# A change to a kernel

A Trainium2 kernel in raw Bass for eight cores. Each change is traced through the code before it is run; then its result is given, and at the end why.

## The inputs

From the reference program:

~~~python
D_MODEL = 2048
BATCH = 16
SEQ = 2048
DEPTH = 1
DEC_BATCH = 32
DEC_SEQ = 16
PAST_LEN = 2048
CHUNK = 64
Q_BLOCK = 128
HEAD_DIM = 128
SB_HEADS = 8
RET_HEADS = 8
SB_WIDTH = SB_HEADS * HEAD_DIM
RET_WIDTH = RET_HEADS * HEAD_DIM
MIX_WIDTH = SB_WIDTH + RET_WIDTH
IN_WIDTH = 4 * SB_WIDTH + 4 * RET_WIDTH
ROPE_BASE = 10000.0
EPS = 1e-6
def setup_inputs(seed: int = 0) -> dict:
    key = jax.random.key(seed)
    ks = jax.random.split(key, 11)
    f32 = jnp.float32
    nrm = jax.random.normal
    return {
        "x_prompt": nrm(ks[0], (BATCH, SEQ, D_MODEL), f32),
        "x_sample": nrm(ks[1], (DEC_BATCH, DEC_SEQ, D_MODEL), f32),
        "cache_sb_k": nrm(ks[2], (DEPTH, DEC_BATCH, PAST_LEN, SB_HEADS, HEAD_DIM), f32),
        "cache_sb_v": nrm(ks[3], (DEPTH, DEC_BATCH, PAST_LEN, SB_HEADS, HEAD_DIM), f32),
        "state_ret": nrm(ks[4], (DEPTH, DEC_BATCH, RET_HEADS, HEAD_DIM, HEAD_DIM), f32),
        "norm_pre": 1.0 + 0.05 * nrm(ks[5], (DEPTH, D_MODEL), f32),
        "w_in": nrm(ks[6], (DEPTH, D_MODEL, IN_WIDTH), f32) * (D_MODEL ** -0.5),
        "sb_head_norm": 1.0 + 0.05 * nrm(ks[7], (DEPTH, SB_WIDTH), f32),
        "ret_head_norm": 1.0 + 0.05 * nrm(ks[8], (DEPTH, RET_WIDTH), f32),
        "w_out": nrm(ks[9], (DEPTH, MIX_WIDTH, D_MODEL), f32) * (MIX_WIDTH ** -0.5),
        "norm_post": 1.0 + 0.05 * nrm(ks[10], (DEPTH, D_MODEL), f32),
    }
~~~

## The kernel

This version passes the check below. Parts that the changes do not touch are left out, as marked.

~~~python
import numpy as np
import concourse.bass as bass
import concourse.mybir as mybir
from concourse.bass_utils import run_bass_kernel_spmd
F32 = mybir.dt.float32
BF16 = mybir.dt.bfloat16
AF = mybir.ActivationFunctionType
ALU = mybir.AluOpType
D = 2048
NDC = 16
T = 2048
NTT = 16
NS = 64
# ... lines 14 to 22 left out
def _consts():
# ... lines 24 to 38 left out
    for h in range(NH):
# ... lines 40 to 45 left out
        ms = np.where(same, np.exp(lg[h] * np.abs((f64 % 16) - (p64 % 16))), 0.0)
# ... lines 47 to 53 left out
    half = 64
    inv = (10000.0 ** (-np.arange(half, dtype=np.float32) / half)).astype(np.float32)
    rope = np.zeros((NTT + 1, 128, 256), np.float32)
    for tt in range(NTT + 1):
# ... lines 58 to 72 left out
class Arena:
# ... lines 74 to 77 left out
    def alloc(self, free_shape, dtype):
# ... lines 79 to 82 left out
        nb = (n * esz + 31) // 32 * 32
# ... lines 84 to 94 left out
class Waiter:
    def __init__(self, h):
        self.h = h
        self.met = {}
    def wait_ge(self, sem, n):
# ... lines 100 to 106 stand in the diff
def schedule():
    cnt = {}
    steps = []
    emit = steps.append
    def up(name, by=1):
        cnt[name] = cnt.get(name, 0) + by
        return cnt[name]
    def at(name):
        return cnt.get(name, 0)
    queue = []
    slot_of, use_of = {}, {}
    def load_next(slot, after):
        if queue:
            key = queue.pop(0)
            slot_of[key] = slot
            if key[0] == "wo":
                emit(("woload", key[1], key[2], slot, after))
            else:
                use_of[key] = up(f"wuse{slot}")
# ... lines 126 to 131 stand in the diff
        if tt == 0:
            for t2 in range(nb - 1):
                emit(("xload", seq, t2))
# ... lines 135 to 143 stand in the diff
    q_at, kt_at, kv_at, gc_at, first_of, last_of, m_of = {}, {}, {}, {}, {}, {}, {}
    sbi, g_n = {}, {}
    def fm(seq, h, tb, kind, key):
        n = up("proj")
        parts = 4 if tb < 4 else 1
        for part in range(parts):
            emit(("fmmm", h, tb, kind, part, parts, n, wkey(key)))
            if part < parts - 1:
                yield 0.864, False
        i = sbi[seq, h, tb]
        if kind == "g":
# ... lines 155 to 161 stand in the diff
                free = sb_last.get(i - 2, 0)
            else:
                free = 0
            emit(("fmev", h, tb, kind, n, i, free))
        yield 0.864 if tb < 4 else 0.46, True
    sb_last = {}
    def inproj(seq, h, tb):
        key = ("sb", seq, h)
        free = last_of.get((seq, h - 2, 3) if tb == 0 else (seq, h - 1, 3), 0)
        if tb < 4:
            for u2 in range(2):
                n = up("proj")
                for part in range(8):
                    emit(("kvmm", tb, u2, part, n, wkey(key)))
                    if part < 7:
                        yield 0.437, False
                emit(("kvev", seq, h, tb, u2, n, up("stg"), free, at("ktr")))
                yield 0.437, True
            kv_at[seq, h, tb] = n
            yield from fm(seq, h, tb, "q", key)
            t = up("ktr")
            emit(("ktr", h, tb, t, n, free, at("trk")))
            kt_at[seq, h, tb] = t
            yield 0.23, True
            yield from fm(seq, h, tb, "g", key)
        else:
            yield from fm(seq, h, tb, "q", key)
            yield from fm(seq, h, tb, "k", key)
            k_n = at("proj")
            kt_at[seq, h, 4] = k_n
            yield from fm(seq, h, tb, "g", key)
            n = up("proj")
            emit(("skvmm", n, wkey(key)))
            emit(("skvev", h, n, up("stg")))
            kv_at[seq, h, 4] = n
            yield 1.75, True
            yield from skt(h, 0)
        if tb == 3:
            load_next(slot_of[key], ("proj", g_n[seq, h, tb]))
    kts_at = {}
    def skt(h, s):
        si = h * 4 + s
# ... lines 204 to 211 left out
    def retention(seq):
        ntiles = NTT + seq
        todo = [(h, tt) for h in range(NH) for tt in range(ntiles)]
        info = {}
        later = []
        def next_later():
# ... lines 218 to 234 stand in the diff
                U = up("U")
                sb = 0
                if tt < NTT - 1:
                    sb = up("sbf")
                    Sb[h, tt] = sb
                so = up("so") if tt == NTT - 1 else at("so")
                emit(("out", seq, h, tt, k, d["n"], U, Sb.get((h, tt - 1), 0), so, at("epd")))
                if tt % 4 == 3:
# ... lines 243 to 249 stand in the diff
                un = up("proj")
                emit(("souts", h, k, d["n"], un, sn, at("epd")))
# ... lines 252 to 260 stand in the diff
        Sb = {}
# ... lines 262 to 275 stand in the diff
                key = ("ret", seq, h)
                n = up("proj")
                info[i] = d = dict(h=h, tt=tt, k=k, n=n)
                if i + 1 < nst:
                    emit(("rope", todo[i + 1][1], k + 1, info[i - 1]["n"] if i else 0))
                if tt == 0:
                    emit(("masks", h, mask_k.get(h - 2, base)))
                if tt == ntiles - 1:
                    mask_k[h] = k
                if seq and tt == 6:
# ... lines 286 to 307 stand in the diff
                    gt = up("gate")
                    gate_at[h, tt // 4] = gt
                    w = 0.864 if tt < NTT else 0.12
                    for part in range(4):
# ... lines 312 to 327 stand in the diff
        sbs = [(h, I) for h in range(NH) for I in blocks_order(h)]
        for i, (h, I) in enumerate(sbs):
            sbi[seq, h, I] = at("sbi") + i
        cnt["sbi"] = at("sbi") + len(sbs)
        quota = RET_QUOTA[seq]
# ... lines 333 to 340 stand in the diff
            if I < 4:
                js = list(range(4 * I + 3, -1, -1))
# ... lines 343 to 351 left out
        def z(b):
            I, j, n = b["I"], b["j"], b["n"]
            if I < 4:
                b["diag"] = geom(I, j)[1]
                if b["diag"]:
                    b["nm"] = up("mask")
                emit(("z", b["h"], I, j, n, q_at[b["i"]], kt_at[seq, b["h"], j // 4], b["i"]))
                emit(("exp", I, j, n, b.get("nm", 0), r_read.get(n - 2, 0)))
            elif j == "new":
                b["diag"] = True
                b["nm"] = up("mask")
                emit(("z0", n, q_at[b["i"]], kt_at[seq, b["h"], 4], b["i"], b["h"]))
                emit(("exp0", n, b["nm"], r_read.get(n - 2, 0), b["h"]))
            else:
                b["diag"] = False
                si = b["h"] * 4 + j
                sz_at[si] = n
                emit(("zs", si, n, kts_at[si], b["i"]))
                emit(("exps", si, n))
# ... lines 371 to 383 left out
        def av(b):
# ... lines 385 to 398 left out
            if b["last"]:
                w = 512 if I < 4 else NS
                m = b["m"]
                while cdef:
                    ep()
                emit(("oev", m, n, w))
                if m < at("attn"):
# ... lines 406 to 427 stand in the diff
                if c is None:
                    return
                us -= c[0]
        def finish(gen, cur):
            us = 0.0
            while cur[0]:
                c = pull(gen)
                us += c[0] if c else 0.0
                if c is None or c[1]:
                    cur[0] = None
            return us
        cur = [None]
# ... lines 440 to 442 left out
        prev = None
        for si, (h, I) in enumerate(sbs):
            blks = plans[si]
            nxt = sbs[si + 1] if si + 1 < len(sbs) else None
            if (h, I) == (NH - 1, 3):
                for c in (2, 3) if seq == 0 else (2,):
                    emit(("wotail", seq, c, at("blk_av")))
            A = pre(inproj(seq, nxt[0], nxt[1])) if nxt else iter(())
# ... lines 451 to 483 stand in the diff
                        elif cur[0] == "B":
                            goA, goB = False, goB
                        if not goA and not goB:
                            break
                        if goA and (not goB or doneA * tb_ <= doneB * ta):
                            c = pull(A)
                            if c is None:
                                A_live = False
                            else:
                                doneA += c[0]
                                cur[0] = None if c[1] else "A"
                        else:
                            c = pull(ret)
                            if c is None:
                                B_live = False
# ... lines 499 to 515 stand in the diff
        av(prev)
        rt(3.0)
        while cdef:
            ep()
            rt(2.0)
    def out_projection(seq, mixed):
        ntiles = NTT + seq
        emit(("estart", seq, at("blk"), at("attn"), at("k"), at("ktr"), at("proj")))
        for tt in range(ntiles):
            A = norm_tile(1, tt) if mixed else iter(())
            w = 128 if tt < NTT else NS
            if tt == 0:
# ... lines 528 to 546 stand in the diff
    for h in range(NH):
        order += [("sb", 0, h), ("ret", 0, h)]
    order += [("wo", 0, 0), ("wo", 0, 1)]
    order += [("sb", 1, 0), ("ret", 1, 0)]
    for h in range(1, NH):
# ... lines 552 to 566 stand in the diff
        return mix(gen, norms(4))
    def mix(gen, other):
        acc = 0.0
        for c in gen:
            yield c
            acc += c[0]
            while c[1] and acc > 1.7:
                acc -= 1.7
                next(other, None)
        for _ in other:
            pass
# ... lines 578 to 585 stand in the diff
    emit(("s_start",))
    for si in range(2):
        emit(("cache", "k", si, 0))
        emit(("cache", "v", si, 0))
# ... lines 590 to 597 stand in the diff
    nc = bass.Bass("TRN2", target_bir_lowering=False)
    def di(n, s):
        return nc.dram_tensor(n, s, F32, kind="ExternalInput").ap()
    def do(n, s):
        return nc.dram_tensor(n, s, F32, kind="ExternalOutput").ap()
# ... lines 603 to 618 left out
    def S(name):
        if name not in sem:
            sem[name] = nc.alloc_semaphore(name)
        return sem[name]
# ... lines 623 to 630 left out
    axn = [[ar.alloc([D], BF16) for _ in range(2)], None]
# ... lines 632 to 653 left out
    tg = ar.alloc([512], F32)
# ... lines 655 to 663 left out
    ca = [ar.alloc([512], BF16) for _ in range(2)]
# ... lines 665 to 674 left out
    axn[1] = [ar.alloc([D], BF16) for _ in range(2)]
# ... lines 676 to 720 left out
    def proj(n):
        return PB[(n - 1) % 3]
    def proj_inc(n):
        return S(f"pd{(n - 1) % 3}")
    def proj_done(n):
        return (S(f"pd{(n - 1) % 3}"), (n - 1) // 3 + 1) if n > 0 else (S("pd0"), 0)
# ... lines 727 to 734 left out
        elif s[0] in ("norm", "kvmm", "skvmm", "fmmm", "qkv", "gate", "souts"):
# ... lines 736 to 740 left out
    def proj_free(n):
        name, count = freed[max(n, 0)]
        return S(name), count
# ... lines 744 to 752 left out
    ms_n, dms_n, g_prev = {}, {}, {}
# ... lines 754 to 757 left out
    for s in steps:
        kind = s[0]
        if kind == "masks":
# ... lines 761 to 770 stand in the diff
            xn_at[s[1], s[2]] = s[4]
        elif kind == "ms":
            ms_n[s[1]] = s[3]
            ms_prev[s[1]] = ms_n.get(s[1] - 1, 0)
# ... lines 775 to 791 left out
    def toks(tb):
        return (T, NS) if tb == 4 else (tb * 512, 512)
    def pe_program():
        pe = Waiter(nc.tensor)
        mm = nc.tensor.matmul
        pe.wait_ge(S("cb_ready"), 1)
# ... lines 798 to 804 stand in the diff
                    pe.wait_ge(S("xn_b"), a)
                pe.wait_ge(*proj_free(n - 3))
                bb = proj(n).bitcast(BF16)
                src = axn[seq][tt % 2]
# ... lines 809 to 812 left out
            elif kind == "kvmm":
                _, tb, u2, part, n, ws = s
                if part == 0:
                    pe.wait_ge(*w_ready(ws, 1))
                    pe.wait_ge(*w_ready(ws, 2))
                    pe.wait_ge(*proj_free(n - 3))
# ... lines 819 to 825 left out
            elif kind == "skvmm":
                _, n, ws = s
                pe.wait_ge(*proj_free(n - 3))
# ... lines 829 to 831 left out
            elif kind == "fmmm":
                _, h, tb, what, part, parts, n, ws = s
                ci = {"q": 0, "k": 1, "g": 3}[what]
                if part == 0:
                    pe.wait_ge(*w_ready(ws, ci))
                    pe.wait_ge(*proj_free(n - 3))
# ... lines 838 to 844 left out
            elif kind == "ktr":
                _, h, tb, t, n, free, trk = s
                pe.wait_ge(*proj_free(n))
# ... lines 848 to 860 left out
            elif kind == "z":
                _, h, I, j, n, q, t, i_ = s
                c0, _, _ = geom(I, j)
                pe.wait_ge(*proj_free(q))
# ... lines 865 to 868 left out
            elif kind == "z0":
                _, n, q, kn, i_, h = s
                pe.wait_ge(*proj_free(q))
                pe.wait_ge(*proj_free(kn))
# ... lines 873 to 875 left out
            elif kind == "zs":
                _, si, n, t, i_ = s
# ... lines 878 to 909 left out
            elif kind == "av":
# ... lines 911 to 913 left out
                pe.wait_ge(*proj_free(kv))
# ... lines 915 to 936 left out
            elif kind == "ms":
                _, m, w, n = s
                pe.wait_ge(S("sq_done"), m)
                pe.wait_ge(*proj_free(n - 3))
                mm(proj(n)[:, 0:w], onesd, csq[:, 0:w], start=True, stop=True).then_inc(proj_inc(n), 1)
            elif kind == "qkv":
                _, tt, part, n, ws = s
                w = 128 if tt < NTT else NS
                if part == 0:
                    for c in range(3):
                        pe.wait_ge(*w_ready(ws, c))
                    pe.wait_ge(*proj_free(n - 3))
# ... lines 949 to 953 left out
            elif kind == "gate":
                _, b, part, n, ws = s
                t0, w = toks(b)
                if part == 0:
                    pe.wait_ge(*w_ready(ws, 3))
                    pe.wait_ge(*proj_free(n - 3))
# ... lines 960 to 977 left out
            elif kind == "sc":
                _, h, tt, k, ok, U = s
# ... lines 980 to 984 left out
                pe.wait_ge(S("S_done"), U)
                mm(scb[0:w, 0:w], t[:, 2 * w:3 * w], t[:, 0:w], start=True, stop=True).then_inc(S("sc_done"), 1)
            elif kind == "out":
                _, seq, h, tt, k, n, U, sbr, so, e = s
# ... lines 989 to 991 left out
                pe.wait_ge(S("S_done"), U - 1)
# ... lines 993 to 998 left out
            elif kind == "souts":
# ... lines 1000 to 1011 left out
                pe.wait_ge(*proj_free(un - 3))
# ... lines 1013 to 1015 left out
            elif kind == "dms":
                _, w, e, n = s
                pe.wait_ge(S("dsq_done"), e)
                pe.wait_ge(*proj_free(n - 3))
                mm(proj(n)[:, 0:w], onesd, dsq[:, 0:w], start=True, stop=True).then_inc(proj_inc(n), 1)
# ... lines 1021 to 1041 left out
    def act_program():
        act = Waiter(nc.scalar)
        af = nc.scalar.activation
# ... lines 1045 to 1052 stand in the diff
                act.wait_ge(S(f"xa{seq}{tt % R}"), 16 * (tt // R + 1))
                act.wait_ge(S("xn_a"), a - 2)
                act.wait_ge(*proj_done(xn_at.get((seq, tt - 2), 0)))
                af(out=xn, in_=x, func=AF.Square, accum_out=st[:, 0:1]).then_inc(S("ssum"), 1)
                act.wait_ge(S("ssum"), a)
                af(out=st[:, 1:2], in_=st[:, 0:1], func=AF.Ln, scale=1.0 / D, bias=EPS).then_inc(S("sln"), 1)
                act.wait_ge(S("sln"), a)
                af(out=st[:, 2:3], in_=st[:, 1:2], func=AF.Exp, scale=-0.5).then_inc(S("rstd"), 1)
                act.wait_ge(S("rstd"), a)
                af(out=xn[:, 1024:2048], in_=x[:, 1024:2048], func=AF.Copy, scale=st[:, 2:3], bias=0.0).then_inc(S("xn_b"), 1)
# ... lines 1063 to 1067 left out
            elif kind == "skt":
                _, si, p, t, zprev, trk = s
# ... lines 1070 to 1085 stand in the diff
                    c0 = geom(I, j)[0]
                    src, e_, sp = pb[n % 2][:, c0:512], ce[:, c0:512], csp[n % 2][:, c0:512]
# ... lines 1088 to 1096 left out
                af(out=e_, in_=src, func=AF.Exp, bias=0.0).then_inc(S("e_done"), 1)
# ... lines 1098 to 1102 left out
                af(out=sp, in_=e_, func=AF.Ln, bias=1.0).then_inc(S("sp_done"), 1)
            elif kind in ("cum", "cum0", "cums"):
# ... lines 1105 to 1116 left out
                af(out=dst, in_=src, func=AF.Exp, bias=0.0).then_inc(S("a_done"), 1)
            elif kind == "sq":
                _, m, w = s
# ... lines 1120 to 1130 stand in the diff
                _, h, sn = s
                act.wait_ge(S("sin"), 16 * (h + 1))
                act.wait_ge(S("o_done"), sin_o[h])
                nc.scalar.copy(out=Sinb, in_=Sin32).then_inc(S("Sinb_done"), 1)
            elif kind == "dec":
                _, h, tt, k, dn, sn = s
                if tt < NTT:
                    q = qk[k % 4]
                    act.wait_ge(S("qk_done"), k)
                    act.wait_ge(S("tr_done"), k - 4)
                    act.wait_ge(S("u_done"), u_at.get(k - 5, 0))
# ... lines 1142 to 1157 stand in the diff
                act.wait_ge(S("tr_done"), k)
                act.wait_ge(S("o_done"), k - 3)
                nc.scalar.copy(out=qkT[k % 3][:, 0:3 * w], in_=trb[:, 0:3 * w]).then_inc(S("qkT_done"), 1)
            elif kind == "out":
                _, seq, h, tt, k, n, U, sbr, so, e = s
                if tt < NTT - 1:
                    act.wait_ge(S("S_done"), U)
                    act.wait_ge(S("o_done"), k)
                    nc.scalar.copy(out=Sbf[tt % 2], in_=S32[h % 2]).then_inc(S("Sbf_done"), 1)
            elif kind == "dsq":
                _, w, e, k = s
# ... lines 1169 to 1179 stand in the diff
                act.wait_ge(S("dep_done"), n_dep[s[1]])
                act.wait_ge(S("S_done"), n_U[s[1]])
# ... lines 1182 to 1187 left out
            elif kind == "emm":
                _, seq, tt, c, e = s
                w = 128 if tt < NTT else NS
                st = estat[0:w, ((e - 1) % 2) * 8:((e - 1) % 2) * 8 + 8]
# ... lines 1192 to 1197 left out
            elif kind == "merge":
                _, seq, tt, e = s
                w = 128 if tt < NTT else NS
                st = estat[0:w, ((e - 1) % 2) * 8:((e - 1) % 2) * 8 + 8]
                act.wait_ge(S("e_sum"), 3 * e)
                af(out=st[:, 6:7], in_=st[:, 4:5], func=AF.Ln, scale=1.0 / D, bias=EPS).then_inc(S("e_ln"), 1)
                act.wait_ge(S("e_ln"), e)
                af(out=st[:, 7:8], in_=st[:, 6:7], func=AF.Exp, scale=-0.5, bias=0.0).then_inc(S("e_rstd"), 1)
    def dve_program():
        dve = Waiter(nc.vector)
        v_ = nc.vector
        dve.wait_ge(S("consts"), 80)
# ... lines 1210 to 1223 stand in the diff
                v_.tensor_tensor(out=hT[:, half * 8:half * 8 + 8, tt * 128:tt * 128 + w], in0=src, in1=gb, op=ALU.mult
                                 ).then_inc(free_inc(n), 1)
            elif kind == "kvev":
                _, seq, h, tb, u2, n, stg, free, t = s
                bv = proj(n).rearrange("p (a b) -> p a b", a=2)
                dve.wait_ge(*proj_done(n))
                dve.wait_ge(S(f"stage{(stg - 1) % 2}"), 32 * ((stg - 1) // 2))
# ... lines 1231 to 1235 left out
            elif kind == "skvev":
                _, h, n, stg = s
                dve.wait_ge(*proj_done(n))
                dve.wait_ge(S(f"stage{(stg - 1) % 2}"), 32 * ((stg - 1) // 2))
                v_.tensor_copy(out=cstage[(stg - 1) % 2][0:NS, 0, :], in_=proj(n)[0:NS, 0:256])
                v_.tensor_copy(out=sq_v[h % 2][0:NS], in_=proj(n)[0:NS, 128:256]).then_inc(free_inc(n), 1)
            elif kind == "fmev":
                _, h, tb, what, n, i_, free = s
                w = toks(tb)[1]
                dve.wait_ge(*proj_done(n))
                if what == "q":
                    dve.wait_ge(S("z_done"), free)
                    v_.tensor_scalar(out=qTb[i_ % 2][:, 0:w], in0=proj(n)[:, 0:w], scalar1=QSCALE, scalar2=None, op0=ALU.mult
# ... lines 1249 to 1256 stand in the diff
                                 ).then_inc(free_inc(n), 1)
            elif kind == "oz":
# ... lines 1259 to 1265 left out
            elif kind == "exp":
                _, I, j, n, nm, r2 = s
                c0, diag, dcol = geom(I, j)
                if diag:
                    t = csp[n % 2][:, dcol:dcol + 128]
                    dve.wait_ge(S("sp_done"), n)
                    v_.tensor_tensor(out=t, in0=t, in1=mask, op=ALU.mult).then_inc(S("sp_mask"), 1)
            elif kind == "exp0":
# ... lines 1274 to 1276 left out
                v_.tensor_tensor(out=RN[0:NS], in0=csp[n % 2][0:NS, 0:NS], in1=smask, op=ALU.mult).then_inc(S("sp_mask"), 1)
# ... lines 1278 to 1305 left out
            elif kind == "am":
# ... lines 1307 to 1310 left out
                v_.tensor_tensor(out=t, in0=t, in1=mask, op=ALU.mult).then_inc(S("a_mask"), 1)
            elif kind == "am0":
                n = s[1]
                dve.wait_ge(S("a_done"), n)
                v_.tensor_tensor(out=ca[n % 2][0:NS, 0:NS], in0=ca[n % 2][0:NS, 0:NS], in1=smask, op=ALU.mult).then_inc(S("a_mask"), 1)
# ... lines 1316 to 1320 left out
            elif kind == "ep2":
                _, m, seq, h, I, gn, i_, n = s
# ... lines 1323 to 1326 left out
                v_.tensor_tensor(out=ctf[:, 0:w], in0=ctf[:, 0:w], in1=crr[:, 0:w], op=ALU.mult).then_inc(S("ctf2"), 1)
                dve.wait_ge(S("ctf2"), m)
                dve.wait_ge(*proj_free(csg_n[gn]))
                dve.wait_ge(S("ys"), 16 * (m - 1))
                v_.scalar_tensor_tensor(out=yst[:, 0:w], in0=ctf[:, 0:w], scalar=gsb[:, h:h + 1], in1=csg[i_ % 3][:, 0:w],
                                        op0=ALU.mult, op1=ALU.mult).then_inc(S("ep_done"), 1)
            elif kind == "rot":
# ... lines 1334 to 1337 left out
                dve.wait_ge(*proj_done(n))
                dve.wait_ge(S("u_done"), u_at.get(k - 5, 0))
                dve.wait_ge(*proj_done(un_at.get(k - 5, 0)))
                v_.tensor_copy(out=vt[k % 5][0:w], in_=proj(n)[0:w, 256:384])
                dve.wait_ge(S(f"rt{k % 2}"), 16 * ((k + 1) // 2))
                dve.wait_ge(S("qk_done"), k - 1)
                for u in range(2):
# ... lines 1345 to 1352 stand in the diff
            elif kind == "sc":
                _, h, tt, k, ok, U = s
# ... lines 1355 to 1359 left out
                v_.tensor_tensor(out=scm[k % 3][0:w, 0:w], in0=scb[0:w, 0:w], in1=m_, op=ALU.mult).then_inc(S("scm_done"), 1)
            elif kind == "out":
                _, seq, h, tt, k, n, U, sbr, so, e = s
                Sd = S32[h % 2]
                dve.wait_ge(S("u_done"), U)
# ... lines 1365 to 1371 left out
                else:
                    dve.wait_ge(S("S_done"), U - 1)
# ... lines 1374 to 1376 left out
            elif kind == "souts":
# ... lines 1378 to 1383 left out
                dve.wait_ge(*proj_done(un))
# ... lines 1385 to 1387 left out
            elif kind == "dep2":
                _, seq, h, b, e, gt, n = s
# ... lines 1390 to 1392 left out
                v_.tensor_tensor(out=dtf[:, 0:w], in0=dtf[:, 0:w], in1=drr[:, 0:w], op=ALU.mult).then_inc(S("dtf2"), 1)
                dve.wait_ge(S("dtf2"), e)
                dve.wait_ge(*proj_free(dsg_n[gt]))
                dve.wait_ge(S("ds"), 16 * (e - 1))
                v_.scalar_tensor_tensor(out=dyst[:, 0:w], in0=dtf[:, 0:w], scalar=gr[:, h:h + 1], in1=dsg[gt % 3][:, 0:w],
                                        op0=ALU.mult, op1=ALU.mult).then_inc(S("dep_done"), 1)
# ... lines 1399 to 1411 left out
            elif kind == "merge":
                _, seq, tt, e = s
                w = 128 if tt < NTT else NS
                st = estat[0:w, ((e - 1) % 2) * 8:((e - 1) % 2) * 8 + 8]
                dve.wait_ge(S("e_sq"), 4 * e)
                dve.wait_ge(S("e_rstd"), e - 2)
                v_.tensor_tensor(out=st[:, 4:5], in0=st[:, 0:1], in1=st[:, 1:2], op=ALU.add).then_inc(S("e_sum"), 1)
                v_.tensor_tensor(out=st[:, 5:6], in0=st[:, 2:3], in1=st[:, 3:4], op=ALU.add).then_inc(S("e_sum"), 1)
                dve.wait_ge(S("e_sum"), 3 * e - 1)
                v_.tensor_tensor(out=st[:, 4:5], in0=st[:, 4:5], in1=st[:, 5:6], op=ALU.add).then_inc(S("e_sum"), 1)
# ... lines 1422 to 1429 left out
    def pool_program():
        pool = Waiter(nc.gpsimd)
        g_ = nc.gpsimd
        def used(after):
            if after is None:
                return
            if after[0] == "proj":
                pool.wait_ge(*proj_done(after[1]))
            else:
                pool.wait_ge(S("e_mm"), after[1])
        for s in steps:
            kind = s[0]
            if kind == "wload":
                _, what, h, slot, after = s
                used(after)
                for c in (1, 2, 0, 3):
                    c0 = (c if what == "sb" else 4 + c) * 1024 + h * 128
                    g_.dma_start(out=wring[slot][:, :, c * 128:(c + 1) * 128], in_=wv[:, :, c0:c0 + 128]).then_inc(S(f"w{slot}{c}"), 16)
            elif kind == "woload":
                _, seq, c, slot, after = s
                used(after)
                g_.dma_start(out=wring[slot], in_=wov[:, :, c * 512:(c + 1) * 512]).then_inc(S(f"wo{c}"), 16)
            elif kind == "wotail":
                _, seq, c, nav = s
                if seq == 0:
                    pool.wait_ge(*proj_done(xn_at[0, NTT - 1]))
# ... lines 1456 to 1459 left out
            elif kind == "rot":
# ... lines 1461 to 1463 left out
                pool.wait_ge(*proj_free(n))
# ... lines 1465 to 1506 left out
    def sp_program():
# ... lines 1508 to 1520 left out
        for s in steps:
# ... lines 1522 to 1537 left out
            elif kind == "kvev":
                _, seq, h, tb, u2, n, stg, free, t = s
                r0 = (tb * 4 + u2 * 2) * 128
                st = cstage[(stg - 1) % 2]
# ... lines 1542 to 1545 left out
            elif kind == "skvev":
                _, h, n, stg = s
                st = cstage[(stg - 1) % 2]
# ... lines 1549 to 1551 left out
            elif kind == "ep2":
                _, m, seq, h, I, gn, i_, n = s
# ... lines 1554 to 1561 left out
            elif kind == "dep2":
                _, seq, h, b, e, gt, n = s
# ... lines 1564 to 1583 left out
            elif kind == "out":
                _, seq, h, tt, k, n, U, sbr, so, e = s
# ... lines 1586 to 1649 left out
    cb, cf, rope, _ = _consts()
# ... lines 1651 to 1689 left out
~~~

## The check

Each version is built for the chip and then run in the instruction-level simulator with its race detector on. The run must end, and the outputs must be finite and agree with the reference within bounds. A version can fail by a data race, a semaphore race, a deadlock, NaN or inf, wrong values, a read of memory that it has not written, or a refusal by the build. The simulator fills memory that was never written with NaN and refuses most reads of bytes that still belong to an earlier tile.

## Change 1, to the kernel above

~~~diff
--- before.py
+++ after.py
@@ -100,7 +100,7 @@
         if n > self.met.get(sem.name, 0):
             self.h.wait_ge(sem, n)
             self.met[sem.name] = n
-RET_QUOTA = ({0: 1, 1: 3, 2: 5, 3: 7}, {0: 1, 1: 3, 4: 4, 2: 4, 3: 5})
+RET_QUOTA = ({0: 0, 1: 2, 2: 5, 3: 9}, {0: 0, 1: 2, 4: 3, 2: 5, 3: 7})
 def geom(I, j):
     jj = j - 4 * I
     return (128 * jj if jj > 0 else 0), jj >= 0, 128 * jj
@@ -126,6 +126,26 @@
                 emit(("wload", key[0], key[2], slot, after))
     def wkey(key):
         return slot_of[key], use_of[key]
+    pend = []
+    def flush():
+        while pend:
+            emit(pend.pop(0))
+    def gate_steps(s):
+        flush()
+        emit(s + (1,))
+        pend.extend([s + (2,), s + (3,)])
+    def pull(gen):
+        c = next(gen, None)
+        if c is not None and c[0] > 0.0 and pend and pend[0][-1] < 9:
+            if fresh[0] == pend[0]:
+                emit(pend.pop(0))
+            fresh[0] = pend[0] if pend else None
+        return c
+    fresh = [None]
+    def drain(gen):
+        while pull(gen) is not None:
+            pass
+        flush()
     def norm_tile(seq, tt):
         ntiles = NTT + seq
         nb = len(A_RING[seq])
@@ -135,9 +155,11 @@
         if tt + nb - 1 < ntiles:
             emit(("xload", seq, tt + nb - 1))
         a = up("a")
+        emit(("nrm", seq, tt, a))
+        yield 0.0, True
         for half in range(2):
             n = up("proj")
-            emit(("norm", seq, tt, half, n, a, axn_at.get((seq, tt - 2, half), 0)))
+            emit(("norm", seq, tt, half, n, a))
             axn_at[seq, tt, half] = n
             yield 0.45, True
     axn_at = {}
@@ -155,7 +177,7 @@
             gt = up("cgate")
             gc_at[i] = gt
             g_n[seq, h, tb] = n
-            emit(("fmg", tb, n, gt, i, at("ep")))
+            gate_steps(("fmg", tb, n, gt, i))
         else:
             if kind == "q":
                 q_at[i] = n
@@ -218,17 +240,26 @@
             s = later.pop(0)
             if s[0] == "dms":
                 s = s + (up("proj"),)
-                later[0] = later[0] + s[-1:]
-                later[1] = later[1] + s[-1:]
+                for j in range(3):
+                    later[j] = later[j] + s[-1:]
                 emit(s)
                 s = later.pop(0)
             emit(s)
         base = at("k")
         nst = len(todo)
+        def sc_step(i):
+            if 0 <= i - 2 < nst:
+                d = info[i - 2]
+                emit(("sc", d["h"], d["tt"], d["k"], at("outk"), at("U")))
+        def dec_step(i):
+            if 0 <= i - 1 < nst:
+                d = info[i - 1]
+                d["dec"] = up("dec" if d["tt"] < NTT else "sdec")
+                emit(("dec", d["h"], d["tt"], d["k"], d["dec"], at("S4")))
         def out_step(i):
-            if not 0 <= i - 3 < nst:
-                return 0.0
-            d = info.pop(i - 3)
+            if not 0 <= i - 2 < nst:
+                return
+            d = info.pop(i - 2)
             cnt["outk"] = d["k"]
             h, tt, k = d["h"], d["tt"], d["k"]
             if tt < NTT:
@@ -243,7 +274,8 @@
                     e = up("epd")
                     emit(("dsq", 512, e, k))
                     later.append(("dms", 512, e))
-                    later.append(("dep1", 512, e))
+                    later.append(("dep1a", 512, e))
+                    later.append(("dep1b", 512, e))
                     later.append(("dep2", seq, h, tt // 4, e, gate_at[h, tt // 4]))
             else:
                 sn = up("S4")
@@ -252,9 +284,9 @@
                 e = up("epd")
                 emit(("dsq", NS, e, k))
                 later.append(("dms", NS, e))
-                later.append(("dep1", NS, e))
+                later.append(("dep1a", NS, e))
+                later.append(("dep1b", NS, e))
                 later.append(("dep2", seq, h, 4, e, gate_at[h, 4]))
-            return 0.3
         cnt["k"] = base + nst
         gate_at = {}
         mask_k = {}
@@ -262,14 +294,12 @@
         if seq:
             emit(("e_end",))
         emit(("rope", todo[0][1], base + 1, 0))
-        for i in range(nst + 3):
+        for i in range(nst + 2):
             if 0 <= i - 2 < nst:
                 d = info[i - 2]
                 cnt["trk"] = d["k"]
                 emit(("tr", d["tt"], d["k"], d["dec"], at("ktr")))
                 yield 0.17, True
-            if later:
-                next_later()
             if i < nst:
                 h, tt = todo[i]
                 k = base + i + 1
@@ -286,22 +316,31 @@
                     emit(("sin", h, at("S4")))
                 for part in range(4):
                     emit(("qkv", tt, part, n, wkey(key)))
-                    c = 0.65
+                    if part == 0 and later:
+                        next_later()
+                    if part == 1:
+                        sc_step(i)
+                        if later:
+                            next_later()
                     if part == 2:
-                        c += out_step(i)
+                        dec_step(i)
+                        if later:
+                            next_later()
                     if part < 3:
-                        yield c, False
+                        yield 0.67, False
+                out_step(i)
                 emit(("rot", h, tt, k, n))
-                yield 0.65, True
+                yield 0.95, True
             else:
-                if later:
+                while later:
                     next_later()
-                yield out_step(i), True
+                sc_step(i)
+                dec_step(i)
+                yield 0.1, True
+                out_step(i)
             if 0 <= i - 1 < nst:
                 d = info[i - 1]
                 h, tt = d["h"], d["tt"]
-                d["dec"] = up("dec" if tt < NTT else "sdec")
-                emit(("dec", h, tt, d["k"], d["dec"], at("S4")))
                 key = ("ret", seq, h)
                 if tt % 4 == 0:
                     n = up("proj")
@@ -312,16 +351,10 @@
                         emit(("gate", tt // 4, part, n, wkey(key)))
                         if part < 3:
                             yield w, False
-                    emit(("dg", tt // 4, n, gt))
+                    gate_steps(("dg", tt // 4, n, gt))
                     yield w, True
                 if tt == ntiles - 1:
                     load_next(slot_of[key], ("proj", n if tt % 4 == 0 else d["n"]))
-            if 0 <= i - 2 < nst:
-                d = info[i - 2]
-                emit(("sc", d["h"], d["tt"], d["k"], at("outk"), at("U")))
-                yield 0.06, True
-            if later:
-                next_later()
         while later:
             next_later()
     def run_attention(seq, ret, blocks_order, pre):
@@ -333,8 +366,7 @@
         cdef = []
         state = dict(prev=None)
         debt = [0.0, 0.0]
-        for _ in pre(inproj(seq, 0, 0)):
-            pass
+        drain(pre(inproj(seq, 0, 0)))
         def block_list(h, I):
             m = up("attn")
             i = sbi[seq, h, I]
@@ -406,22 +438,21 @@
                     emit(("oz", m + 1))
                 cdef.append(("sq", m, w))
                 cdef.append(("ms", m, w))
-                cdef.append(("ep1", m, w))
+                cdef.append(("ep1a", m, w))
+                cdef.append(("ep1b", m, w))
                 cdef.append(("ep2", m, seq, b["h"], I, gc_at[b["i"]], b["i"]))
         ms_at = {}
         def ep():
             s = cdef.pop(0)
             if s[0] == "ms":
                 ms_at[s[1]] = up("proj")
-            if s[0] in ("ms", "ep1", "ep2"):
+            if s[0] in ("ms", "ep1a", "ep1b", "ep2"):
                 s = s + (ms_at[s[1]],)
             emit(s)
             if s[0] == "ms":
                 ep()
             if s[0] == "ep2":
                 up("ep")
-        def pull(gen):
-            return next(gen, None)
         def rt(us):
             while us > 0:
                 c = pull(ret)
@@ -451,33 +482,21 @@
             ca = (4.4 if nxt[1] == 4 else 14.1) if nxt else 0.0
             cb_ = quota[I] * 3.915 if h + I > 0 else 0.0
             cb_ += debt[0]
-            wts = [(512 - geom(I, b["j"])[0]) / 512 + 0.35 if I < 4 else 1.0 for b in blks]
-            tot = sum(wts)
             L = len(blks)
             doneA = doneB = 0.0
             A_live = nxt is not None
             B_live = True
-            cw = 0.0
             for bi, b in enumerate(blks):
                 nb = blks[bi + 1] if bi + 1 < L else (plans[si + 1][0] if nxt else None)
-                if bi == L - 1 and A_live:
-                    if cur[0] == "B":
-                        doneB += finish(ret, cur)
-                    for c in A:
-                        pass
-                    A_live = False
-                    cur[0] = None
-                if nb is not None:
-                    z(nb)
                 sk = skt(h, bi + 1) if I == 4 and bi + 1 <= 3 else None
-                for halfslot in range(2):
-                    cw += wts[bi] / 2
-                    tb_ = cb_ * cw / tot
-                    ta = max(ca * min(1.0, cw / (tot - wts[-1])), 0.01)
+                for seg, share in enumerate((0.4, 0.7, 1.0)):
+                    done = (bi + share) / L
+                    tb_ = cb_ * done
+                    ta = max(ca * min(1.0, done * L / (L - 0.6)), 0.01)
                     if sk is not None:
                         pull(sk)
                     while True:
-                        goA = A_live and doneA < ta and not (bi == 0 and halfslot == 0 and seq + si > 0)
+                        goA = A_live and doneA < ta and not (bi == 0 and seg == 0 and seq + si > 0)
                         goB = B_live and doneB < tb_
                         if cur[0] == "A":
                             goA, goB = goA, False
@@ -499,17 +518,25 @@
                             else:
                                 doneB += c[0]
                                 cur[0] = None if c[1] else "B"
-                    if sk is not None:
+                    if sk is not None and seg == 0:
                         pull(sk)
-                    if cdef:
-                        ep()
-                    if halfslot == 0:
+                    if seg == 0:
+                        if bi == L - 1 and A_live:
+                            if cur[0] == "B":
+                                doneB += finish(ret, cur)
+                            drain(A)
+                            A_live = False
+                            cur[0] = None
+                        if nb is not None:
+                            z(nb)
+                    if seg == 1:
                         cum(b)
                         if prev is not None:
                             av(prev)
+                    if cdef:
+                        ep()
                 if sk is not None:
-                    for c in sk:
-                        pass
+                    drain(sk)
                 prev = b
             debt[0] = cb_ - doneB
         finish(ret, cur)
@@ -528,19 +555,17 @@
                 emit(("exload", seq, tt, at("e") + 1))
             if tt + 1 < ntiles:
                 emit(("yload", seq, tt + 1))
+            next(A, None)
             e = up("e")
             for c in range(4):
                 emit(("emm", seq, tt, c, e))
-                if c in (0, 1):
+                if c in (1, 2):
                     next(A, None)
-            for _ in A:
-                pass
             emit(("merge", seq, tt, e))
             if tt + 1 < ntiles:
                 emit(("exload", seq, tt + 1, e + 1))
         if mixed:
-            for _ in norm_tile(1, NTT):
-                pass
+            drain(norm_tile(1, NTT))
     def plain(gen):
         return gen
     order = []
@@ -552,15 +577,15 @@
         order += [("sb", 1, h), ("ret", 1, h)]
     order += [("wo", 1, 0), ("wo", 1, 1), ("wo", 1, 3)]
     queue.extend(order)
-    for slot in range(3):
-        load_next(slot, None)
+    load_next(0, None)
     todo = [norm_tile(0, tt) for tt in range(NTT)]
     def norms(k):
         for _ in range(k):
             if todo:
                 yield from todo.pop(0)
-    for _ in norms(4):
-        pass
+    drain(norms(4))
+    load_next(1, None)
+    load_next(2, None)
     def with_norms(gen):
         if not todo:
             return gen
@@ -578,8 +603,7 @@
     ret0 = retention(0)
     run_attention(0, ret0, lambda h: (0, 1, 2, 3), with_norms)
     emit(("yload", 0, 0))
-    for _ in ret0:
-        pass
+    drain(ret0)
     out_projection(0, True)
     for slot in (slot_of["wo", 0, 0], slot_of["wo", 0, 1]):
         load_next(slot, ("e", 4 * at("e")))
@@ -590,8 +614,7 @@
     ret1 = retention(1)
     run_attention(1, ret1, lambda h: (0, 1, 4, 2, 3) if h else (0, 1, 2, 4, 3), plain)
     emit(("yload", 1, 0))
-    for _ in ret1:
-        pass
+    drain(ret1)
     out_projection(1, False)
     return steps
 def build():
@@ -761,10 +784,10 @@
             uses[s[1] % 2] += 1
         elif kind == "sc":
             cfd_use[s[3]] = uses[s[1] % 2]
-        elif kind == "fmg":
+        elif kind == "fmg" and s[-1] == 1:
             csg_n[s[3]] = s[2]
             g_prev[s[2]], g_last = g_last, s[2]
-        elif kind == "dg":
+        elif kind == "dg" and s[-1] == 1:
             dsg_n[s[3]] = s[2]
             g_prev[s[2]], g_last = g_last, s[2]
         elif kind == "norm" and s[3] == 1:
@@ -798,7 +821,7 @@
         for s in steps:
             kind = s[0]
             if kind == "norm":
-                _, seq, tt, half, n, a, prev = s
+                _, seq, tt, half, n, a = s
                 w = 128 if tt < NTT else NS
                 pe.wait_ge(S("xn_a"), a)
                 if half:
@@ -1045,8 +1068,8 @@
         act.wait_ge(S("consts"), 80)
         for s in steps:
             kind = s[0]
-            if kind == "norm" and s[3] == 0:
-                _, seq, tt, half, n, a, prev = s
+            if kind == "nrm":
+                _, seq, tt, a = s
                 w = 128 if tt < NTT else NS
                 R = len(A_RING[seq])
                 x, st, xn = ax[seq][tt % R][0:w], astat[a % 2][0:w], axn[seq][tt % 2][0:w]
@@ -1070,16 +1093,20 @@
                 act.wait_ge(S("ktr_done"), t)
                 act.wait_ge(S("z_done"), zprev)
                 nc.scalar.copy(out=KTs[:, p * 512:(p + 1) * 512], in_=ktb).then_inc(S("kt_done"), 1)
-            elif kind == "fmg":
-                _, tb, n, gt, i_, ep = s
+            elif kind in ("fmg", "dg"):
+                tb, n, gt, stage = s[1], s[2], s[3], s[-1]
                 w = toks(tb)[1]
-                act.wait_ge(*proj_done(n))
-                act.wait_ge(*proj_free(g_prev[n]))
-                af(out=tg[:, 0:w], in_=proj(n)[:, 0:w], func=AF.Exp, scale=-1.0, bias=0.0).then_inc(S("cg"), 1)
-                act.wait_ge(S("cg"), 3 * gt - 2)
-                af(out=tg[:, 0:w], in_=tg[:, 0:w], func=AF.Ln, bias=1.0).then_inc(S("cg"), 1)
-                act.wait_ge(S("cg"), 3 * gt - 1)
-                af(out=tg[:, 0:w], in_=tg[:, 0:w], func=AF.Exp, scale=-1.0, bias=0.0).then_inc(S("cg"), 1)
+                cnt = S("cg") if kind == "fmg" else S("dg")
+                if stage == 1:
+                    act.wait_ge(*proj_done(n))
+                    act.wait_ge(*proj_free(g_prev[n]))
+                    af(out=tg[:, 0:w], in_=proj(n)[:, 0:w], func=AF.Exp, scale=-1.0, bias=0.0).then_inc(cnt, 1)
+                elif stage == 2:
+                    act.wait_ge(cnt, 3 * gt - 2)
+                    af(out=tg[:, 0:w], in_=tg[:, 0:w], func=AF.Ln, bias=1.0).then_inc(cnt, 1)
+                else:
+                    act.wait_ge(cnt, 3 * gt - 1)
+                    af(out=tg[:, 0:w], in_=tg[:, 0:w], func=AF.Exp, scale=-1.0, bias=0.0).then_inc(cnt, 1)
             elif kind in ("exp", "exp0", "exps"):
                 if kind == "exp":
                     _, I, j, n, nm, r2 = s
@@ -1120,11 +1147,13 @@
                 act.wait_ge(S("O_out"), m)
                 act.wait_ge(*proj_done(ms_prev.get(m, 0)))
                 af(out=csq[:, 0:w], in_=ctf[:, 0:w], func=AF.Square, bias=0.0).then_inc(S("sq_done"), 1)
-            elif kind == "ep1":
+            elif kind == "ep1a":
                 _, m, w, n = s
                 act.wait_ge(*proj_done(n))
                 act.wait_ge(S("ep_done"), m - 1)
                 af(out=crr[:, 0:w], in_=proj(n)[:, 0:w], func=AF.Ln, bias=EPS).then_inc(S("ln_done"), 1)
+            elif kind == "ep1b":
+                _, m, w, n = s
                 act.wait_ge(S("ln_done"), m)
                 af(out=crr[:, 0:w], in_=crr[:, 0:w], func=AF.Exp, scale=-0.5, bias=0.0).then_inc(S("rr_done"), 1)
             elif kind == "sin":
@@ -1142,16 +1171,6 @@
                     af(out=qd[k % 4], in_=q[:, 0, :], func=AF.Copy, scale=cf[:, dr + h:dr + h + 1], bias=0.0)
                     af(out=kd[k % 5], in_=q[:, 1, :], func=AF.Copy, scale=cf[:, dw + h:dw + h + 1], bias=0.0
                        ).then_inc(S("dec_done"), 1)
-            elif kind == "dg":
-                _, b, n, gt = s
-                w = toks(b)[1]
-                act.wait_ge(*proj_done(n))
-                act.wait_ge(*proj_free(g_prev[n]))
-                af(out=tg[:, 0:w], in_=proj(n)[:, 0:w], func=AF.Exp, scale=-1.0, bias=0.0).then_inc(S("dg"), 1)
-                act.wait_ge(S("dg"), 3 * gt - 2)
-                af(out=tg[:, 0:w], in_=tg[:, 0:w], func=AF.Ln, bias=1.0).then_inc(S("dg"), 1)
-                act.wait_ge(S("dg"), 3 * gt - 1)
-                af(out=tg[:, 0:w], in_=tg[:, 0:w], func=AF.Exp, scale=-1.0, bias=0.0).then_inc(S("dg"), 1)
             elif kind == "tr":
                 _, tt, k, dn, t = s
                 w = 128 if tt < NTT else NS
@@ -1169,11 +1188,13 @@
                 act.wait_ge(S("oe_done"), k)
                 act.wait_ge(*proj_done(dms_prev.get(e, 0)))
                 af(out=dsq[:, 0:w], in_=dtf[:, 0:w], func=AF.Square, bias=0.0).then_inc(S("dsq_done"), 1)
-            elif kind == "dep1":
+            elif kind == "dep1a":
                 _, w, e, n = s
                 act.wait_ge(*proj_done(n))
                 act.wait_ge(S("dep_done"), e - 1)
                 af(out=drr[:, 0:w], in_=proj(n)[:, 0:w], func=AF.Ln, bias=EPS).then_inc(S("dln_done"), 1)
+            elif kind == "dep1b":
+                _, w, e, n = s
                 act.wait_ge(S("dln_done"), e)
                 af(out=drr[:, 0:w], in_=drr[:, 0:w], func=AF.Exp, scale=-0.5, bias=0.0).then_inc(S("drr_done"), 1)
             elif kind == "estart":
@@ -1210,14 +1231,16 @@
         v_.tensor_copy(out=cb, in_=cbf).then_inc(S("cb_ready"), 1)
         for s in steps:
             kind = s[0]
-            if kind == "norm":
-                _, seq, tt, half, n, a, prev = s
+            if kind == "nrm":
+                _, seq, tt, a = s
                 w = 128 if tt < NTT else NS
                 x, st = ax[seq][tt % len(A_RING[seq])][0:w], astat[a % 2][0:w]
-                if half == 0:
-                    dve.wait_ge(S("rstd"), a)
-                    v_.tensor_scalar(out=axn[seq][tt % 2][0:w, 0:1024], in0=x[:, 0:1024], scalar1=st[:, 2:3], scalar2=None, op0=ALU.mult
-                                     ).then_inc(S("xn_a"), 1)
+                dve.wait_ge(S("rstd"), a)
+                v_.tensor_scalar(out=axn[seq][tt % 2][0:w, 0:1024], in0=x[:, 0:1024], scalar1=st[:, 2:3], scalar2=None, op0=ALU.mult
+                                 ).then_inc(S("xn_a"), 1)
+            elif kind == "norm":
+                _, seq, tt, half, n, a = s
+                w = 128 if tt < NTT else NS
                 dve.wait_ge(*proj_done(n))
                 src = proj(n).bitcast(BF16).rearrange("p (a b) -> p a b", a=8)[:, :, 0:w]
                 gb = gains[:, half * 8:half * 8 + 8].unsqueeze(2).broadcast_to([128, 8, w])
@@ -1249,8 +1272,8 @@
                                      ).then_inc(free_inc(n), 1)
                 else:
                     v_.tensor_copy(out=sq_k[h % 2], in_=proj(n)[:, 0:w]).then_inc(free_inc(n), 1)
-            elif kind == "fmg":
-                _, tb, n, gt, i_, ep = s
+            elif kind == "fmg" and s[-1] == 3:
+                _, tb, n, gt, i_, _ = s
                 w = toks(tb)[1]
                 dve.wait_ge(S("cg"), 3 * gt)
                 v_.tensor_tensor(out=csg[i_ % 3][:, 0:w], in0=proj(n)[:, 0:w], in1=tg[:, 0:w], op=ALU.mult
@@ -1345,8 +1368,8 @@
                     i = v_.tensor_tensor(out=r4[:, u], in0=X[:, :, u, :].unsqueeze(1).broadcast_to([w, 2, 2, 64]),
                                          in1=rt[k % 2][0:w], op=ALU.mult)
                 i.then_inc(free_inc(n), 1)
-            elif kind == "dg":
-                _, b, n, gt = s
+            elif kind == "dg" and s[-1] == 3:
+                _, b, n, gt, _ = s
                 w = toks(b)[1]
                 dve.wait_ge(S("dg"), 3 * gt)
                 v_.tensor_tensor(out=dsg[gt % 3][:, 0:w], in0=proj(n)[:, 0:w], in1=tg[:, 0:w], op=ALU.mult).then_inc(free_inc(n), 1)
~~~

### Trace

1. Hunks in order.
 - `RET_QUOTA`: pacing numbers only.
 - New `pend`, `flush`, `gate_steps`, `pull`, `drain`: a gate becomes three steps. Stage 1 is emitted at once; stages 2 and 3 are deferred.
 - `norm_tile`: a new "nrm" step (ACT statistics, DVE first half) with its own `yield 0.0, True`; "norm" loses its `prev` field.
 - `fm`: `gate_steps(("fmg", tb, n, gt, i))`.
 - `retention`: "dep1" is split into "dep1a"/"dep1b"; `out_step` goes from i-3 to i-2; sc/dec/later move inside the qkv parts.
 - `run_attention`: `drain`, ep1a/ep1b, three segments per block.
 - `out_projection`, prologue: moved `next(A)` calls, `drain`, a later load of slots 1 and 2.
 - Engine programs: PE, ACT and DVE unpack the new tuples. ACT runs gate stages 1 to 3 on `tg`; DVE multiplies at stage 3. `g_prev` is recorded at stage 1.

2. Tuple shapes. "fmg" is `("fmg", tb, n, gt, i, stage)` and "dg" is `("dg", b, n, gt, stage)`. ACT reads s[1], s[2], s[3], s[-1], which fits both. DVE unpacks six for fmg and five for dg, which also fits. "norm" has six fields on PE and DVE. "dep1a" is `("dep1a", w, e, n)`; the loop over `later[0..2]` appends n to dep1a, dep1b and dep2, whose DVE unpack ends in n. These match.

3. Buffer `tg`: can a second gate overwrite it before the first is consumed? `gate_steps` calls `flush()` first, so all three stages of the older gate precede stage 1 of the newer one. Stage 1 also waits `proj_free(g_prev[n])`, which is the DVE multiply that read `tg`. The data side holds.

4. Deferral has a price. The projection bank of a gate is `PB[(n - 1) % 3]`, and it is freed only by the DVE multiply with `.then_inc(free_inc(n), 1)`, now run only for `s[-1] == 3`. PE waits `proj_free(n - 3)` before any projection n. Question: can three more projections be allocated and emitted between stage 1 and stage 3?

5. Rate of emission. `pull` calls `next(gen, None)` first and only afterwards emits from `pend`, and only if `c is not None`. In the pull that emits stage 1, `fresh[0]` is not yet `pend[0]`, so it is merely set. Stage 2 can come at the earliest after the whole body of the next `next(gen)`; stage 3 one pull later. If that next call ends the generator, `c` is None and nothing is emitted until `drain`'s `flush()`.

6. First use: `drain(pre(inproj(seq, 0, 0)))` with seq 0 and `pre = with_norms`, which returns `mix(gen, norms(4))`. The prologue's `drain(norms(4))` popped 4 of 16 tiles and used projections 1 to 8. `todo` still holds 12, so `mix` is taken. No retention generator is pulled here, so the order is fixed.

7. Running `mix` by hand. `norms(4)` now has 12 yields, three per tile: nrm, half 0, half 1.
 - kv u2=0 takes n=9: eight chunks of 0.437, the last True, acc 3.496. Two `next(other)`: nrm of tile 4, then half 0 with n=10. acc 0.096.
 - kv u2=1 takes n=11: acc 3.592. Two calls: half 1 with n=12, then nrm of tile 5. acc 0.192.
 - "q" takes n=13: four chunks of 0.864, acc 3.648. Two calls: n=14 and n=15. acc 0.248.
 - ktr: 0.23, acc 0.478, no call.
 - "g" takes n=16: four fmmm parts, then `gate_steps` emits fmg stage 1 for n=16, with stages 2 and 3 in `pend`, and yields 0.864, True. `pull` sets `fresh`.

8. The next pull. `mix` resumes after `yield c`, acc 3.934, so two calls: nrm of tile 6, then its half 0 with n=17. Then `for c in gen` asks `inproj` for more; tb is 0, so it ends. Then `for _ in other: pass` runs the four remaining yields: half 1 of tile 6 with n=18, nrm of tile 7, half 0 with n=19, half 1 with n=20. `mix` ends, `pull` returns None, `drain` leaves its loop and flushes stages 2 and 3 for n=16.
 The step order is therefore: fmg1(16), nrm, norm 17, norm 18, nrm, norm 19, norm 20, fmg2(16), fmg3(16).

9. Following the queues. Projection 19 lies in bank (19-1)%3 = 0, and 16 in (16-1)%3 = 0.
 - PE, norm 19: `pe.wait_ge(*proj_free(n - 3))`, that is proj_free(16).
 - DVE, norm 19: `dve.wait_ge(*proj_done(n))`, which needs PE's norm 19.
 - The free of 16 is DVE's multiply in fmg3(16), which stands after norm 19 in the DVE program.
 DVE waits for PE's norm 19, and PE waits for a DVE instruction behind that wait. The Trainium skill says VectorE's queue is strict FIFO, so the later multiply cannot overtake, and a wait in the stream blocks what follows. The cycle is closed even if ACT runs stages 2 and 3 without trouble.

10. Could the wait be met otherwise? The definitions of `free_inc` and `freed` are in omitted lines. `free_inc(n)` takes n, as `proj_inc(n)` does with its per-bank `pd` semaphores. If it is per bank, bank 0 gets no free beyond 13's before fmg3, and the cycle stands. If it were one running count, the frees of 17 and 18 could satisfy it and PE would overwrite bank 0 while DVE still needs 16, wrong values instead. The per-n signature favours the first reading.

11. Was this order safe before? The old "fmg" was one step, emitted before norm 17, so DVE freed 16 before reaching norm 19. The added yield in `norm_tile` also raised the tail: with 8 yields, the 8 calls of step 7 would have consumed all of them by the end.

12. Other places, briefly. Within `run_attention`, an `inproj` under `mix` that reaches `drain(A)` has the same tail; a retention pull may emit a stage in between, so those are less certain. After the 16 tiles are used, `with_norms` returns `gen` itself. In `retention`, after a "dg" the next pulls emit a tr and one qkv part, with at most a `dms` and an `ms` beside them, which sits near the three-bank limit but is not needed for the verdict.

13. ep1a/ep1b keep their waits: ln_done by m, then crr rewritten in place by Exp, as before. The removed DVE `if half == 0` work moved to "nrm", emitted before both halves, and PE still waits `xn_a` at a.

14. Weighing. The stall at projection 19 arises in the prologue on every schedule, before any attention block, and no data race is met earlier on the printed lines. The forecast is a deadlock; the remaining doubt is the unseen `free_inc`, which could turn it into wrong values from bank 0.

Verdict before the run: it deadlocks (chance of passing: 5 in 100).

### Result

The version deadlocked.

~~~text
DeadlockException: Deadlock detected!
simulate(): machine quiescent with 5 timeline(s) still parked — deadlock:
  Core 0: DVE waits for PE, PE waits for DVE.
  Core 0: DVE is stuck at I-38511 (EventSemaphore, just before kernel.py:1247): pd0 (Sem103) is 6 and must be >= 7. PE I-299 (Matmult, kernel.py:833) would add 1, but comes 8 instructions after I-291, where PE is stuck; 274 more instructions would add to it.
  Core 0: PE is stuck at I-291 (EventSemaphore, just before kernel.py:833): pf0 (Sem102) is 5 and must be >= 6. DVE I-38512 (TensorTensor, kernel.py:1247) would add 1, but comes 1 instruction after I-38511, where DVE is stuck; 225 more instructions would add to it.
  Core 0: SP is stuck at I-51008 (EventSemaphore, just before kernel.py:1567): pf2 (Sem108) is 6 and must be >= 7. DVE I-38532 (TensorCopy, kernel.py:1258) would add 1, but comes 21 instructions after I-38511, where DVE is stuck; 226 more instructions would add to it.
  Core 0: PL is stuck at I-49177 (EventSemaphore, just before kernel.py:1489): pf2 (Sem108) is 6 and must be >= 11. DVE I-38532 (TensorCopy, kernel.py:1258) would add 1, but comes 21 instructions after I-38511, where DVE is stuck; 226 more instructions would add to it.
  Core 0: ACT is stuck at I-26929 (EventSemaphore, just before kernel.py:1124): z_done (Sem117) is 0 and must be >= 1. PE I-311 (Matmult, kernel.py:890) would add 1, but comes 20 instructions after I-291, where PE is stuck; 679 more instructions would add to it.
~~~

## Trying a fix

Step 9 found it: pd0 6 of 7 is projection 19, pf0 5 of 6 the free of 16. A repair must emit stage 3 before any third later projection. The same slip threatens `souts`: dms, ms and `un` can precede `rot`.

~~~diff
--- before.py
+++ after.py
@@ -111,4 +111,6 @@
     def up(name, by=1):
         cnt[name] = cnt.get(name, 0) + by
+        if name == "proj" and pend and cnt[name] - 3 >= pend[0][2]:
+            flush()
         return cnt[name]
     def at(name):
@@ -329,6 +331,6 @@
                     if part < 3:
                         yield 0.67, False
+                emit(("rot", h, tt, k, n))
                 out_step(i)
-                emit(("rot", h, tt, k, n))
                 yield 0.95, True
             else:
~~~

Allocating projection 19 now flushes the two stages of 16 before its norm step, so DVE frees bank 0 first; every later gate gets the same bound. Emitting `rot` first leaves only the output of k-3 ahead of it, as in the passing version. The risk is a race or a second ordering fault in the moved retention steps, which the prologue stall hid. Chance of passing: 77 in 100.

The patched version failed with a data race.

~~~text
RaceCondition: Single-core race (core 0)
WRITE(arena) without proper synchronization with prior op READ(arena) which is PE instruction #10179, but this WRITE is only synchronized with PE instructions through #10174.
Prior Instruction I-13086 :  PE Matmult out=[dt.float32@pb0_set+64:[[512, 128], [1, 16]]] in=[dt.bfloat16@arena_set+78032:[[106224, 128], [1, 16]], dt.bfloat16@arena_set+67072:[[106224, 128], [1, 128]]] start_tensor_calc=False stop_tensor_calc=False tile_size=(128, 128) tile_position=(0, 0) 
Current Instruction I-32720 : ACT TensorCopy out=[dt.bfloat16@arena_set+67072:[[106224, 128], [1, 512]]] in=[dt.bfloat16@pb6_set+512:[[1024, 128], [1, 512]]]  update:S[kt_done]++1
~~~

### A second try, on top of the first

The first fault is gone; another that it hid now shows. ACT TensorCopy writes 512 columns of `KTs`, which is `skt`. PE #10179, a sample score matmul (`zs`), still reads them, while ACT has waited only through #10174. `KTs` holds one sample, whose transpose runs in parts p. Formerly each block emitted `z(nb)` before pulling `skt(h, bi + 1)`. The change moved `z(nb)` to the end of segment 0, behind two pulls. Likely, by the left-out plan, `new` comes first, so at bi 0 `nb` is sample 0 while the pulls bring sample 1. `sz_at` then has no entry for sample 0, and the likely source of `zprev` gives an older count. A repair can emit every piece after `z(nb)`. Moving the pulls keeps the new place of the scores.

~~~diff
--- before.py
+++ after.py
@@ -496,5 +496,5 @@
                     tb_ = cb_ * done
                     ta = max(ca * min(1.0, done * L / (L - 0.6)), 0.01)
-                    if sk is not None:
+                    if sk is not None and seg > 0:
                         pull(sk)
                     while True:
@@ -521,6 +521,4 @@
                                 doneB += c[0]
                                 cur[0] = None if c[1] else "B"
-                    if sk is not None and seg == 0:
-                        pull(sk)
                     if seg == 0:
                         if bi == L - 1 and A_live:
@@ -532,4 +530,6 @@
                         if nb is not None:
                             z(nb)
+                        if sk is not None:
+                            pull(sk)
                     if seg == 1:
                         cum(b)
~~~

Each sample's scores now precede the first piece of the next sample, so `z_done` can cover the read. Three pulls follow in the block and `drain(sk)` emits what remains before the next block. Sequence 0 ran without a report up to here. The risk lies in the rest of sequence 1: the left-out cache loads, and projections now emitted before `av(prev)` in segment 1. Chance of passing: 80 in 100.

The patched version passed the check.

The run confirms both repairs together (not run on a chip). It proves neither the `rot` swap, which no run tested alone and whose need was not shown, nor the left-out `zprev` source and sample order, at which the second try guessed. The first try's "must emit stage 3 before any third later projection" is stricter than the fault asks: stage 3 may follow PE's matmuls of that projection, as long as neither it nor stages 1 and 2 stand behind a wait that needs that projection or later PE work. The patch cures both faults. It gives up part of the spacing: at a third later projection both stages leave together, and `skt` pieces lose their place ahead of the scores.

## Why change 1 failed

First fault: a DVE free that feeds PE's wait on `proj_free(n - 3)` has to stand, in DVE's stream, before any DVE wait on projection n, and the ACT stages that it waits for have to stand before any ACT wait on projection n. The three-bank ring in the code gives that rule; before change 1, fmg was one step. Second: with one `KTs`, the next sample's copy belongs after the scores that read the present one; `z(nb)` ahead of the pulls ensured it. A chip would hang at the first: the Trainium skill makes VectorE's queue strict FIFO.

The trace in hindsight. The deadlock was rightly forecast; steps 7 to 9 decided it, and they hold. pf2 at 6 shows norm 18 finished.

False: step 11, "emitted before norm 17" and "DVE freed 16". With two yields per tile the old gate is projection 18, after norms 16 and 17, with only 19 and 20 following it in that `mix`. Its "8 calls of step 7" are six in step 7 and two in step 8. Its conclusion that the old order was safe stands.

Step 10 rested on the left-out `free_inc`; pf0 and pf2 settle that it is per bank, so no early overwrite of bank 0. Step 12's retention estimate is a guess that no run tested. Its `drain(A)` doubt concerns the same `mix` tail, which the guard in `up` covers in the patched version.

The trace missed the second fault. Step 1 names "three segments per block" but no step asks where `pull(sk)` now stands against `z(nb)`.

To carry over. When a step that frees a ring buffer is split and its later stages deferred, run by hand every generator wrapper that emits several steps within one `next`, its tail included, and count ring allocations between the first stage and the freeing one. When a read is moved later in the order, look for every overwrite of its buffer that it now passes.
